# A change to a kernel

A Trainium2 kernel in raw Bass. Each change is traced through the code before it is run; then its result is given, and at the end why.

## The inputs

From the reference program:

~~~python
D_MODEL = 1024
BATCH = 1
SEQ = 512
DEPTH = 1
GRID_W = 64
PLE_DIM = 256
ATT_HEADS = 8
ATT_KV_HEADS = 2
HEAD_DIM = 128
Q_BLOCK = 128
ROPE_THETA = 10000.0
DN_HEADS = 8
DN_DK = 128
DN_DV = 128
CONV_K = 5
CHUNK = 64
EPS = 1e-6
ATT_W = ATT_HEADS * HEAD_DIM
KV_W = ATT_KV_HEADS * HEAD_DIM
DN_KW = DN_HEADS * DN_DK
DN_VW = DN_HEADS * DN_DV
IN_SIZES = (ATT_W, KV_W, KV_W, ATT_W,
            DN_KW, DN_KW, DN_VW, 2 * DN_HEADS, 2 * DN_HEADS, DN_VW,
            D_MODEL, D_MODEL)
IN_W = ATT_W + 2 * KV_W + ATT_W + 2 * DN_KW + DN_VW + 4 * DN_HEADS + DN_VW + 2 * D_MODEL
CTX_LEN = 256
GLA_HEADS = 4
GLA_DK = 64
GLA_DV = 128
GLA_WIDTH = GLA_HEADS * GLA_DV
GATE_RANK = 16
GATE_NORMALIZER = 16.0
POOL_WINDOWS = (2, 4, 8, 16)
POOL_GROUP = 128
POOL_WIDTH = POOL_GROUP * len(POOL_WINDOWS)
MIX_WIDTH = GLA_WIDTH + POOL_WIDTH
Q_COLS = GLA_HEADS * GLA_DK
K_COLS = GLA_HEADS * GLA_DK
V_COLS = GLA_WIDTH
G_COLS = GLA_WIDTH
A_COLS = 2 * GATE_RANK
OFF_K = Q_COLS
def setup_inputs(seed=0):
    out = dict(first_inputs(seed))
    for name, value in second_inputs(seed + 1).items():
        if name != "x":
            out[name + "_2"] = value
    return out
def setup_inputs(seed=0):
    import zlib
    import numpy as np
    out = dict(_drawn_inputs(seed))
    spreads = {}
    factors = {'q_norm': 7.639,
     'k_norm': 8.0,
     'ple_norm': 3.0,
     'norm1_g_2': 3.633,
     'b_decay_2': 3.991,
     'gla_norm_g_2': 23.201,
     'pool_scale_2': 15.747,
     'dn_norm': 5.037,
     'norm_post': 3.817,
     'norm2_g_2': 8.0}
    for name, (base, spread) in spreads.items():
        noise = np.random.default_rng([zlib.crc32(name.encode()), seed]).standard_normal(out[name].shape)
        drawn = base * np.exp(spread * noise) if base else spread * noise
        out[name] = __import__('jax').numpy.asarray(drawn.astype(out[name].dtype))
    for name, factor in factors.items():
        out[name] = (out[name] * factor).astype(out[name].dtype)
    return out
~~~

## The kernel

This version passes the check below. Parts that the changes do not touch are left out, as marked.

~~~python
from contextlib import ExitStack
import numpy as np
import concourse.bass as bass
from concourse import mybir
F32 = mybir.dt.float32
U32 = mybir.dt.uint32
ALU = mybir.AluOpType
ACT = mybir.ActivationFunctionType
AXX = mybir.AxisListType.X
P = 128
SEQ, DM = 512, 1024
NT = SEQ // P
KC = DM // P
EPS = 1e-6
HD = 128
NH, NKV = 8, 2
# ... lines 17 to 21 left out
NTC = CTX // P
CH2 = 64
H2, DK2, DV2 = 4, 64, 128
# ... lines 25 to 35 left out
CK = 64
NCK = SEQ // CK
C_ID, C_ONE = 0, 128
# ... lines 39 to 41 left out
C_BLE = C_DG + CK
C_BGE, C_BGT, C_BLT = C_BLE + P, C_BLE + 2 * P, C_BLE + 3 * P
C_EPS = C_BLE + 4 * P
# ... lines 45 to 48 left out
C_SEL = C_REV + EPG
C_N = C_SEL + 32
V_PRE, V_DN, V_N1, V_N2, V_GLA, V_PS, V_BADA, V_C, V_CC = 0, 8, 9, 17, 25, 26, 30, 78, 86
V_N = 94
# ... lines 53 to 99 left out
class Lane:
    def __init__(self, eng, chain):
        self.eng, self.chain = eng, chain
        self.raised, self.followed = {}, {}
        self.i, self.per, self.at = None, {}, None
    def value(self, table, sem):
        n = table[sem]
        if self.i is None or not self.per.get((id(table), sem), 0):
            return n
        return self.i * self.per[(id(table), sem)] + n
    def did(self, ins, sem=None, also=()):
        sem = self.chain if sem is None else sem
        ins.then_inc(sem, 1)
        self.raised[sem] = self.raised.get(sem, 0) + 1
# ... lines 114 to 122 stand in the diff
    def need(self, sem, n=1):
        self.followed[sem] = self.followed.get(sem, 0) + n
        self.eng.wait_ge(sem, self.value(self.followed, sem))
    def enter(self, i, raised, followed):
        self.i = i
        self.per = {}
        for s, n in raised.items():
            self.raised.setdefault(s, 0)
            self.per[(id(self.raised), s)] = n
# ... lines 132 to 134 left out
        self.at = (dict(self.raised), dict(self.followed))
    def leave(self, turns):
        for table, before in ((self.raised, self.at[0]), (self.followed, self.at[1])):
            for s in table:
                per = self.per.get((id(table), s), 0)
                assert table[s] - before.get(s, 0) == per, (s, table[s] - before.get(s, 0), per)
                table[s] = before.get(s, 0) + turns * per
        self.i, self.per = None, {}
def build(nc, a, out, dumps):
    ctx = ExitStack()
    with ctx:
        def sb(name, *shape):
            return ctx.enter_context(nc.sbuf_tensor(name, [P, *shape], F32))
        def sem(name):
            return ctx.enter_context(nc.semaphore(name))
        const = sb("const", C_N)
        ident = const[:, C_ID:C_ID + P]
        ones = const[:, C_ONE:C_ONE + P]
# ... lines 153 to 156 left out
        blk = [const[:, C_BLE:C_BLE + P], const[:, C_BGE:C_BGE + P]]
        blk_rest = [const[:, C_BGT:C_BGT + P], const[:, C_BLT:C_BLT + P]]
        eps = const[:, C_EPS:C_EPS + 1]
        eps128 = const[:, C_EPS + 1:C_EPS + 2]
        one = const[:, C_EPS + 2:C_EPS + 3]
        fold = const[:, C_SEL:C_SEL + 32]
        wslot01 = sb("wslot01", 2, KC * WC)
        cols = sb("cols", V_N)
# ... lines 165 to 181 left out
        top = [0]
        def at(off, *shape):
            n = int(np.prod(shape))
            assert off + n <= ARENA, (off, n)
            top[0] = off + n
            v = arena[:, off:off + n]
            if len(shape) == 1:
                return v
            names = "abcde"[:len(shape)]
            return v.rearrange(f"p ({' '.join(names)}) -> p {' '.join(names)}",
                               **{k: s for k, s in zip(names[1:], shape[1:])})
        K = 256
        hT = at(0, KC, SEQ)
        mixT = at(16 * K, KC, SEQ)
        B = 32 * K
# ... lines 197 to 228 left out
        top[0] = D + 16 * K
# ... lines 230 to 246 left out
        assert top[0] <= 32 * K
# ... lines 248 to 251 left out
        assert top[0] <= D + 16 * K
# ... lines 253 to 270 left out
        g2T = at(B + 8 * K, H2, SEQ)
        catT = at(B + 16 * K, KC, SEQ)
        k2 = at(B + 48 * K, NT + NTC, 256)
        v2 = at(top[0], NT + NTC, 512)
# ... lines 275 to 277 left out
        bdec = at(top[0], 512)
        wpool = at(top[0], len(WINDOWS), P)
        gtrow = at(top[0], DM)
        la_at = top[0]
        la = at(top[0], NT + NTC, 512)
        G = top[0]
        pm = at(G, 2, NT, SEQ)
        pmT = at(top[0], 2, SEQ)
# ... lines 286 to 291 stand in the diff
        swork = at(top[0], 2, 2, 2, P)
        qb = at(0, 2, 2, SEQ)
        kb = at(8 * K, 2, 2, SEQ)
        sprev = at(16 * K, 2, 2, 8, P)
        wo23 = [at(la_at, KC, WC), at(kst_at, KC, WC)]
# ... lines 297 to 302 stand in the diff
        yacc = x3n
        h3T = h2T
        rowf = at(B + 16 * K, DM)
        rowg = at(B + 20 * K, DM)
        xg = at(16 * K, 2, DM)
        lg = at(16 * K, NT, 4 + NE)
        rgrp = at(top[0], 3, NT, NG)
        rexp = at(top[0], NT, NE)
# ... lines 311 to 322 left out
        assert top[0] <= 24 * K
# ... lines 324 to 348 left out
        assert top[0] <= after_ygat
        top[0] = after_ygat
# ... lines 351 to 362 left out
        pss = ctx.enter_context(nc.psum_tensor("pss", [P, 4, 512], F32))
# ... lines 364 to 374 left out
        s = {n: sem(n) for n in names}
        for n in """mix_kept kk_ready bx_ready be_ready bn_ready bsub_ready rhs_ready ex_ready e_ready cc_ready z_ready
                tte_ready tt_ready vb_ready r_ready vn_ready kdec_ready st_ready o_ready at_pre at_ready sum_ready qs_ready tap_ready rk_in rk_out bt_ready""".split():
            s[n] = sem(n)
        for k in range(4):
            s["ld_w", k] = sem(f"ld_w{k}")
        for k in range(2):
            s["ld_pm", k] = sem(f"ld_pm{k}")
            s["ld_win", k] = sem(f"ld_win{k}")
            s["ld_wout", k] = sem(f"ld_wout{k}")
            s["ygat_ready", k] = sem(f"ygat_ready{k}")
# ... lines 386 to 422 left out
        for key, col, n in (("k2", O2_K, 256), (("v2", 0), O2_V, 256), (("v2", 1), O2_V + 256, 256), ("q2", O2_Q, 256),
# ... lines 424 to 429 left out
        slot_of, before, turn_of, last = [], [], [], {}
        for end, many in slot_group:
            start = len(slot_of)
            for n in range(start, end):
                k = (n - start) % many
                slot_of.append(k)
                before.append(last.get(k, (-1, 0))[0])
                turn_of.append(last.get(k, (-1, 0))[1] + 1)
# ... lines 438 to 450 left out
        for i in range(NH * NT + 2):
# ... lines 452 to 454 left out
                steps.append(("turn", i - 2))
                if (i - 2) % NT == NT - 1:
                    steps.append(("head", (i - 2) // NT))
            if i in (2, 11, 16, 25):
                steps.append(("ada_rows", i))
            if i in (4, 13, 18, 27):
                steps.append(("ada_turn", i))
            if i in (6, 8, 20, 22):
# ... lines 463 to 469 stand in the diff
            return V_CONV + j + (j >= 2) + (j > 12) + (j > 18)
        def step_of(n):
            return (0, n) if n < NCK // 2 else (1, NCK - 1 - n)
        def chunk(q, x):
            c = NCK - 1 - q if x else q
            return slice(c * CK, (c + 1) * CK)
        HX = [slice(0, CK), slice(CK, P)]
        def off_block(g, x):
            lower = x == g
            i, j = (32, 0) if lower else (0, 32)
            return slice(x * CK + i, x * CK + i + 32), slice(x * CK + j, x * CK + j + 32), j, i
        def coef(v, g, q, h, n=1):
            c = g * 32 + q * 8 + h
            return v[:, c:c + n]
        def tap(j, k):
            c = k * 24 + ((j + 8) % 16 if j < 16 else j)
            return ccols[:, c:c + 1]
        def spread(v, n=P):
            return v.unsqueeze(2).broadcast_to([P, v.shape[1], n])
        def over(v, m):
# ... lines 490 to 495 stand in the diff
                c = (3 if n < 4 else 7) - c
            return (NT if n < 4 else 0) + c // 2, c % 2
        def chunk_col(d, n):
            t, u = chunk_at(d, n)
            return 2 * t + u
        def state_at(d, m2, n):
            if n < 4:
                return swork[:, n % 2, d, m2, :]
            if n == 12:
                return None
            t, u = chunk_at(d, n)
            return sprev[:, d, m2, 2 * t + u, :]
        def scale_rows(eng, L, V, g):
            for x in range(2):
                o = inv_N[HX[x], g, :, :]
                b = inv_b[HX[x], g, :]
                rows_ = b.unsqueeze(2).broadcast_to([CK, 32, 32]) if x == g else b.unsqueeze(1).broadcast_to([CK, 32, 32])
                L.did(V.tensor_tensor(o, o, rows_, ALU.mult))
# ... lines 514 to 517 left out
        def eliminate(L, V, g, j):
            m, w = 31 - j, j + 1
            t = inv_p[g][:, 0:m * w].rearrange("p (i c) -> p i c", c=w)
            L.did(V.tensor_tensor(t, inv_N[:, g, j + 1:32, j:j + 1].broadcast_to([P, m, w]),
                                  inv_X[:, g, j:j + 1, 0:w].broadcast_to([P, m, w]), ALU.mult))
# ... lines 523 to 526 left out
        def _(sp):
            issued = [0]
            def load(dst, src, name):
                sp.dma_start(dst, src).then_inc(s[name], 16)
            def stream_to(key):
                while True:
                    n = issued[0]
                    k, src, _, _ = weights[n]
                    if before[n] >= 0:
                        sp.wait_ge(s["w_used"], before[n] + 1)
                    sp.dma_start(slot_view(n), src).then_inc(s["ld_w", slot_of[n]], 16)
# ... lines 538 to 544 left out
            def rows(dst, row, src, n):
                sp.dma_start(dst[row:row + n, :], src.rearrange("(r n) -> r n", n=P)).then_inc(s["ld_vecs"], 16)
# ... lines 547 to 647 left out
        def _(pe):
            L = Lane(pe, None)
            jobs = {"v": 0, "s": 0}
            banks = {"v": psv, "s": pss}
            at_slot = [0]
            mm, tr = nc.tensor.matmul, nc.tensor.transpose
            def bank(r):
                n = jobs[r]
                if n >= 4:
                    pe.wait_ge(s["free_" + r], n - 3)
                jobs[r] += 1
                return banks[r][:, n % 4, :]
# ... lines 660 to 693 left out
            def turn_chunks(v):
# ... lines 695 to 698 left out
                m.then_inc(s["full_s"], 1)
# ... lines 700 to 703 left out
            def ada_rows():
                w = slot(("ada", ada[0]))
                strips(bank("s"), csilu, w, WC).then_inc(s["full_s"], 1)
                used()
                ada[0] += 1
            def ada_turn():
# ... lines 710 to 714 left out
                m.then_inc(s["full_s"], 1)
# ... lines 716 to 732 left out
            strips(bank("s"), w, hT, SEQ).then_inc(s["full_s"], 1)
            used()
            for t in range(NT):
                if t == 1:
# ... lines 737 to 741 left out
                    m.then_inc(s["full_v"], 1)
# ... lines 743 to 757 left out
            for what, i in steps:
                h, t = divmod(i, NT)
                if what == "scores":
                    mm(bank("s"), qkT[:, h, t * P:(t + 1) * P], qkT[:, NH + h // (NH // NKV), :], start=True,
                       stop=True).then_inc(s["full_s"], 1)
# ... lines 763 to 769 left out
                elif what == "head":
                    L.need(s["pT_ready"], NT)
                    kv = 1280 + (i // (NH // NKV)) * HD
                    product(bank("s"), [(atok[:, k, kv:kv + HD], pT[:, i % 2, k, :]) for k in range(NT)])\
                        .then_inc(s["full_s"], 1)
# ... lines 775 to 792 left out
            def grow(n):
                pe.wait_ge(s["rhs_ready"], n + 1)
                mm(bank("v"), same, dRG[:, n % 2, :, :].rearrange("p h f -> p (h f)"), start=True, stop=True)\
                    .then_inc(s["full_v"], 1)
            def key_query(n):
                g, q = step_of(n)
                o = bank("v")
                for h in range(NH):
                    for x in range(2):
                        ck = chunk(q, x)
                        m = mm(o[HX[x], h * CK:(h + 1) * CK], kT[:, h, ck], qT[:, h, ck], start=True, stop=True)
                m.then_inc(s["full_v"], 1)
            def off_first(n):
# ... lines 806 to 814 left out
                m.then_inc(s["full_s"], 1)
            def off_second(n):
# ... lines 817 to 823 left out
                m.then_inc(s["full_s"], 1)
# ... lines 825 to 832 left out
            def new_values(n, hg):
# ... lines 834 to 843 left out
                m.then_inc(s["full_s"], 1)
            def key_values(n, hg):
# ... lines 846 to 851 left out
                for x in range(2):
                    m[x].then_inc(s["full_v"], 1)
            def intra(n, hg):
# ... lines 855 to 861 left out
                m.then_inc(s["full_v"], 1)
            for j in range(24 + 2):
                if j == 2:
# ... lines 865 to 872 left out
                    m.then_inc(s["full_v"], 1)
# ... lines 874 to 881 left out
                if 0 <= i < 16:
# ... lines 883 to 887 left out
                    m.then_inc(s["full_s"], 1)
# ... lines 889 to 891 left out
                if j in KK_AT:
                    pe.wait_ge(s["silu_ready"], NH)
                    for q in KK_AT[j]:
                        o = bank("s")
                        for h in range(NH):
                            for x in range(2):
                                ck = chunk(q, x)
                                m = mm(o[HX[x], h * CK:(h + 1) * CK], kT[:, h, ck], kT[:, h, ck], start=True, stop=True)
                        m.then_inc(s["full_s"], 1)
# ... lines 901 to 1023 left out
            for src, n in ((h2T, SEQ), (hcT, CTX)):
                strips(bank("v"), w, src, n).then_inc(s["full_v"], 1)
            used()
            for b in range(2):
# ... lines 1028 to 1031 left out
                if b == 0:
                    pe.wait_ge(s["ld_small"], 16 * 10)
                    L.need(s["a2_ready"], 2)
                    for t in range(NT + NTC):
                        mm(bank("v"), a2T[:, t * P:(t + 1) * P], wdec, start=True, stop=True)\
                            .then_inc(s["full_v"], 1)
            L.need(s["p2_ready"], 2 * NT)
            for g in range(4 + 1):
                if g < 4:
                    pe.wait_ge(s["ld_pm", g % 2], 16 * (g // 2 + 1))
                    o = bank("v")
                    product(o, [(p2[:, k, g * P:(g + 1) * P], pm[:, g % 2, k, :]) for k in range(NT)])\
                        .then_inc(s["full_v"], 1)
                    pe.drain().then_inc(s["pool_used"], 1)
                if g >= 1:
                    L.need(s["mT_ready"])
                    o = bank("s")
                    mm(o, wpool[:, g - 1, :], pmT[:, (g - 1) % 2, :], start=True, stop=True)\
                        .then_inc(s["full_s"], 1)
            phase(5)
            L.need(s["la_ready"], NT + NTC)
            for d in range(2):
                for m2 in range(2):
                    col = d * 256 + m2 * P
                    o = bank("s")
                    for t in range(NT):
                        m = mm(o[:, t * P:(t + 1) * P], la[:, t, col:col + P], blk[d], start=True, stop=True)
                    m.then_inc(s["full_s"], 1)
                    o = bank("s")
                    for t in range(NTC):
                        m = mm(o[:, t * P:(t + 1) * P], la[:, NT + t, col:col + P], blk[d], start=True, stop=True)
                    m.then_inc(s["full_s"], 1)
            for t in range(NT + NTC):
                o = bank("s")
                for d in range(2):
                    m = mm(o[:, d * 256:(d + 1) * 256], blk_rest[d], la[:, t, d * 256:(d + 1) * 256],
                           start=True, stop=True)
                m.then_inc(s["full_s"], 1)
            L.need(s["kst_ready"], NT + NTC)
            L.need(s["k2_ready"])
            for n in range(12):
# ... lines 1073 to 1093 stand in the diff
                    m = mm(o[:, c * P:(c + 1) * P], mod[:, 16 + c0 + c, 0:1].broadcast_to([P, P]), ident,
                           start=True, stop=True)
# ... lines 1096 to 1119 stand in the diff
            def logits(t):
                L.need(s["h3_ready"])
                L.need(s["half_ready"])
                token_tile("v", wrt, t, h3T, 0, NG + NE)
# ... lines 1124 to 1133 stand in the diff
                    m = mm(first[b][:, 0:WC], catT[:, c, 0:P], wo2[b][:, c, :], start=False, stop=(c == 3))
                m.then_inc(s["full_v"], 1)
            for t in range(1, NT):
                for b in range(4):
                    token_tile("v", wo2[b], t, catT)
                turn_x3(t - 1)
                if t >= 2:
                    logits(t - 2)
# ... lines 1142 to 1145 left out
            for c0 in (0, 4):
                o = bank("v")
                for c in range(4):
                    m = mm(o[:, c * P:(c + 1) * P], mod[:, 40 + c0 + c, 0:1].broadcast_to([P, P]), ident,
                           start=True, stop=True)
                m.then_inc(s["full_v"], 1)
            L.need(s["picked_ready"])
            o = bank("v")
            mm(o[:, 0:NT * NE], const[:, C_LT:C_LT + P], picked.rearrange("p t n -> p (t n)"), start=True, stop=False)
            ahead = before_t.rearrange("p t n -> p (t n)")
            mm(o[:, 0:NT * NE], ones, ahead[:, 0:NT * NE], start=False, stop=True)
            mm(o[:, NT * NE:(NT + 1) * NE], ones, ahead[:, NT * NE:], start=True, stop=True)\
                .then_inc(s["full_v"], 1)
            o = bank("v")
            for t in range(NT):
                L.need(s["table_ready"])
                for k in range(2):
                    slots = tok_at[:, t, k, :, :].rearrange("p r (i x) -> p (r i) x", x=2)
                    for x in range(2):
                        m = mm(o[x * CAP:(x + 1) * CAP, 0:ROUNDS * NP], rplaced[:, 2 * t + k, :], slots[:, :, x],
                               start=(t == 0 and k == 0), stop=(t == NT - 1 and k == 1))
            m.then_inc(s["full_v"], 1)
            pe.wait_ge(s["xg_k0"], 16)
            def turn_xg(o, k, h):
                for c in range(4):
                    m = tr(o[:, c * P:(c + 1) * P], xg[:, k, h * 4 + c::KC], ident)
                m.then_inc(s["full_v"], 1)
            for h in range(2):
                turn_xg(bank("v"), 0, h)
            v0, s0 = jobs["v"], jobs["s"]
            assert s0 % 4 == S_MOE, s0
            rounds = rounds_of(pe)
            with pe.Fori(0, rounds * (NP // 2)) as i:
                nv, ns = [0], [0]
                def vbank():
                    k = nv[0]
                    nv[0] += 1
                    pe.wait_ge(s["free_v"], i * 8 + (v0 + k - 3))
                    return psv[:, (v0 + k) % 4, :]
                def sbank():
                    k = ns[0]
                    ns[0] += 1
                    pe.wait_ge(s["free_s"], i * 4 + (s0 + k - 3))
                    return pss[:, (s0 + k) % 4, :]
                for k in range(2):
# ... lines 1191 to 1197 left out
                    m.then_inc(s["full_s"], 1)
# ... lines 1199 to 1206 left out
                    m.then_inc(s["full_s"], 1)
                    pe.wait_ge(s["ld_wout", k], i * 32 + 32)
                    pe.wait_ge(s["hidT_ready"], i * 2 + (k + 1))
                    for c0 in (0, 512):
# ... lines 1211 to 1215 left out
                        m.then_inc(s["full_v"], 1)
                    pe.drain().then_inc(s["wout_used"], 1)
        @block.scalar
        def _(act):
            L = Lane(act, s["chain_s"])
            seen = [0]
            A = nc.scalar.activation
            def full():
                L.need(s["full_s"])
                seen[0] += 1
                return pss[:, (seen[0] - 1) % 4, :]
            def evict(dst, n, sig, func=ACT.Copy, **kw):
                b = full()
                src = b[:, 0:n]
                if len(dst.shape) == 3:
                    src = src.rearrange("p (a b) -> p a b", b=dst.shape[2])
                L.did(A(dst, src, func, **kw), s[sig] if sig else None, [s["free_s"]])
# ... lines 1233 to 1246 left out
            def turned(dst, t, gains, shifts):
                b = full()
                for c in range(4, KC):
                    o, src = dst[:, c, t * P:(t + 1) * P], b[:, (c - 4) * P:(c - 3) * P]
                    g = gains[:, c:c + 1]
                    if shifts is None:
                        ins = A(o, src, ACT.Copy, scale=g)
                    else:
                        ins = A(o, src, ACT.Identity, scale=g, bias=shifts[:, c:c + 1])
# ... lines 1256 to 1329 left out
            def off_second(n):
# ... lines 1331 to 1333 left out
                for x in range(2):
                    _, jb, _, ic = off_block(g, x)
                    L.did(A(dTT[jb, n % 2, :, ic:ic + 32], b[jb, 0:256].rearrange("p (h n) -> p h n", h=NH), ACT.Copy,
                            scale=-1.0), s["tt_ready"] if x else None, [s["free_s"]] if x else [])
            for j in range(24 + 2):
                if j < 24:
                    act.wait_ge(s["full_v"], conv_job(j) + 1)
# ... lines 1341 to 1365 left out
                if j < 24:
                    L.need(s["conv_ready"])
                    dst = kT[:, j, :] if j < 8 else qT[:, j - 8, :] if j < 16 else cst[:, j % 2, :]
# ... lines 1369 to 1375 left out
            for n in range(NCK):
# ... lines 1377 to 1385 left out
                if n:
                    for hg in range(2):
# ... lines 1388 to 1390 left out
                        for h in range(hg * 4, hg * 4 + 4):
                            o = dQS[:, h, :] if g else oacc[:, q, h, :]
                            ins = A(o, b[:, (h % 4) * HD:(h % 4 + 1) * HD], ACT.Copy, scale=coef(co_eG, g, q, h))
# ... lines 1394 to 1423 left out
            for t in range(NT):
                b = full()
                L.did(A(x1T[:, 4:8, t * P:(t + 1) * P], by4(b), ACT.Copy), None, [s["half_ready"], s["free_s"]])
            for b in range(4):
                for t in range(NT):
                    evict(sg[:, t, b * WC:(b + 1) * WC], WC, "sg_ready", ACT.Sigmoid)
# ... lines 1430 to 1435 left out
            for t in range(NTC):
                evict(k2[:, NT + t, :], 256, None)
            for t in range(NT):
                act.wait_ge(s["x1_ready"], NT + t + 1)
                L.did(A(sg[:, NT - 1, :], x1[:, t, :], ACT.Square, accum_out=ss[:, 32 + t:33 + t]))
            L.did(A(ss[:, 32:32 + NT], ss[:, 32:32 + NT], ACT.Sqrt, bias=eps, scale=1.0 / DM), s["rs_out"])
# ... lines 1442 to 1444 left out
            for t in range(NT):
                evict(k2[:, t, :], 256, None)
            for j in range(2):
                evict(k2T[:, j, :], SEQ, "k2_ready")
            for j in range(2):
                evict(q2T[:, j, :], SEQ, "k2_ready", ACT.Copy, scale=DK2 ** -0.5)
            for j in range(4):
                evict(g2T[:, j, :], SEQ, "k2_ready", ACT.Silu)
            for t in range(NT + NTC):
                L.need(s["absz_ready"])
                L.did(A(zabs[t], zabs[t], ACT.Exp, scale=-1.0))
            for t in range(NT + NTC):
                L.did(A(zabs[t], zabs[t], ACT.Ln, bias=one), s["lz_ready"])
            for g in range(4):
                b = full()
                L.did(A(catT[:, 4 + g, :], b, ACT.Copy, scale=cols[:, V_PS + g:V_PS + g + 1]), s["cat_ready"], [s["free_s"]])
            phase(5)
            for n in range(4):
                d, m2 = divmod(n, 2)
                b = full()
                if n >= 2:
                    act.wait_ge(s["qb_ready"], n - 1)
                L.did(A(eb[:, n % 2, :], b, ACT.Exp, scale=1.0 / GATE_NORM))
                L.did(A(enb[:, n % 2, :], b, ACT.Exp, scale=-1.0 / GATE_NORM))
                ends = b.rearrange("p (c i) -> p c i", i=CH2)[:, :, CH2 - 1 if d == 0 else 0]
                L.did(A(dec2[:, d, m2, 0:8], ends, ACT.Exp, scale=1.0 / GATE_NORM), s["bexp_ready"], [s["free_s"]])
                b = full()
                ends = b[:, 0:CTX].rearrange("p (c i) -> p c i", i=CH2)[:, :, CH2 - 1 if d == 0 else 0]
                L.did(A(dec2[:, d, m2, 8:12], ends, ACT.Exp, scale=1.0 / GATE_NORM), s["bexp_ready"], [s["free_s"]])
# ... lines 1474 to 1490 stand in the diff
                    turned(h3T, t - 1, gain[:, 16:24], mod[:, 24:32, 0])
                root(ss[:, t:t + 1])
            turned(h3T, NT - 1, gain[:, 16:24], mod[:, 24:32, 0])
            L.need(s["lg_ready"])
            L.did(A(lexp, lexp, ACT.Exp), s["lexp_ready"])
            q0 = seen[0]
            act.sem_inc(s["st_y0"], 16)
            act.sem_inc(s["st_y1"], 16)
            rounds = rounds_of(act)
            with act.Fori(0, rounds) as r:
                act.wait_ge(s["combined"], r + 1)
                with act.Fori(0, NP // 2) as ir:
                    i = r * (NP // 2) + ir
                    L.enter(i, {s["sil_ready"]: 2, s["hidT_ready"]: 2, s["free_s"]: 2, s["chain_s"]: 4},
                            {s["full_s"]: 4, s["sil_used"]: 2, s["yb_ready"]: 2})
                    for k in range(2):
                        L.need(s["full_s"])
                        L.need(s["sil_used"])
                        L.did(A(sil[:, k, :], pss[:, (q0 + 2 * k) % 4, 0:DE], ACT.Silu), None, [s["sil_ready"]])
                        L.need(s["full_s"])
                        L.did(A(hidT[:, k, :, :], pss[:, (q0 + 2 * k + 1) % 4, 0:2 * P].rearrange("p (c n) -> p c n", c=2),
                                ACT.Copy), None, [s["hidT_ready"], s["free_s"]])
# ... lines 1513 to 1515 left out
            for t in range(NT):
                act.wait_ge(s["x3_ready"], NT + t + 1)
                L.did(A(ygat[:, 0, t, :], x3[:, t, :], ACT.Square, accum_out=ss[:, t:t + 1]), s["sq_ready"])
                L.did(A(ss[:, t:t + 1], ss[:, t:t + 1], ACT.Sqrt, bias=eps, scale=1.0 / DM), s["rs_out"])
        @block.gpsimd
        def _(pool):
# ... lines 1522 to 1526 left out
            def rows(n):
# ... lines 1528 to 1530 left out
                L.did(TT(dRG[:, n % 2, :, :], spread(coef(co_g, g, q, 0, NH), CK), over(tri64[g], NH), ALU.mult),
                      s["rhs_ready"])
            def diagonal(n):
# ... lines 1534 to 1537 left out
                src = TT32[:, g, q * 8:(q + 1) * 8, :].unsqueeze(2).broadcast_to([P, NH, 2, 32])
                m = diag32.rearrange("p (a n) -> p a n", a=2).unsqueeze(1).broadcast_to([P, NH, 2, 32])
# ... lines 1540 to 1636 left out
        def _(dve):
            L = Lane(dve, s["chain_v"])
            seen = [0]
            V = nc.vector
            def full():
                L.need(s["full_v"])
                seen[0] += 1
                return psv[:, (seen[0] - 1) % 4, :]
# ... lines 1645 to 1653 left out
            def mul(o, x, y, *sig):
                L.did(V.tensor_tensor(o, x, y, ALU.mult), *sig)
            def add(o, x, y, *sig):
                L.did(V.tensor_tensor(o, x, y, ALU.add), *sig)
            def scale(o, x, c, *sig):
# ... lines 1659 to 1678 left out
            for t in range(NT):
# ... lines 1680 to 1690 left out
                sq4 = sqA.rearrange("p h (u n) -> p u h n", u=2)
# ... lines 1692 to 1698 left out
            L.did(V.tensor_copy(gb[:, :, :], b[:, 0:NT * 32].rearrange("p (t n) -> p t n", t=NT)), s["free_v"])
            for i in range(NH * NT + 1):
                if i < NH * NT:
                    dve.wait_ge(s["full_s"], score_job[i] + 1)
# ... lines 1703 to 1825 left out
            for n in range(NCK):
                g, q = step_of(n)
                more = n + 1 < NCK
                if n:
                    for hg in range(2):
                        dve.wait_ge(s["vb_ready"], 2 * n + hg + 1)
                        b = full()
                        for h in range(hg * 4, hg * 4 + 4):
                            ins = V.scalar_tensor_tensor(dVB[:, h, :], b[:, (h % 4) * HD:(h % 4 + 1) * HD],
# ... lines 1835 to 1844 left out
                if more:
                    for hg in range(2):
                        for x in range(2):
# ... lines 1848 to 1853 left out
                            for h in range(hg * 4, hg * 4 + 4):
                                v = state[:, d, h, :]
                                ins = V.scalar_tensor_tensor(v, v, coef(co[:, 6 + x, :], g, q, h),
# ... lines 1857 to 1943 left out
                L.did(V.tensor_copy(v2[:, NT + t, 0:256], b[:, 0:256]), s["free_v"])
            L.need(s["rs_out"])
            L.did(V.reciprocal(ss[:, 32:32 + NT], ss[:, 32:32 + NT]))
            phase(4)
            for t in range(NT):
                scale(xn[:, t, :], x1[:, t, :], ss[:, 32 + t:33 + t], s["x2_ready"])
            for t in range(NT):
                turned(h2T, t, gain[:, 0:8], mod[:, 0:8, 0], "h2_ready")
            for b2 in range(2):
                for t in range(NT + (NTC if b2 else 0)):
                    b = full()
                    L.did(V.tensor_copy(v2[:, t, b2 * 256:(b2 + 1) * 256], b[:, 0:256]), s["free_v"])
            for c0, n in ((0, SEQ), (SEQ, CTX)):
                b = full()
                L.did(V.tensor_copy(a2T[:, c0:c0 + n], b[:, 0:n]), s["a2_ready"], [s["free_v"]])
            for b2 in range(2):
                for t in range(NT):
                    b = full()
                    L.did(V.tensor_copy(p2[:, t, b2 * 256:(b2 + 1) * 256], b[:, 0:256]), s["p2_ready"],
                          [s["free_v"]])
                if b2 == 0:
                    dve.wait_ge(s["ld_small"], 16 * 10)
                    for t in range(NT + NTC):
                        z = la[:, t, :]
                        b = full()
                        add(z, b, bdec, s["free_v"])
                        L.did(V.scalar_tensor_tensor(zabs[t], z, -1.0, z, ALU.mult, ALU.max), s["absz_ready"])
            for g in range(4):
                b = full()
                if g >= 2:
                    dve.wait_ge(s["cat_ready"], g - 1)
                L.did(V.tensor_copy(pmT[:, g % 2, :], b), s["mT_ready"], [s["free_v"]])
# ... lines 1976 to 1981 left out
            for n in range(4):
                d, m2 = divmod(n, 2)
                L.need(s["bexp_ready"], 2)
                mul(qb[:, d, m2, :], q2T[:, m2, :], eb[:, n % 2, :])
                mul(kb[:, d, m2, :], k2T[:, m2, :], enb[:, n % 2, :], s["qb_ready"])
            for t in range(NT + NTC):
                L.need(s["kexp_ready"])
                kv = kst[:, t, :].rearrange("p (d n) -> p d n", d=2)
                mul(kv, kv, k2[:, t, :].unsqueeze(1).broadcast_to([P, 2, 256]), s["kst_ready"])
            L.did(V.memset(swork[:, 0, :, :, :], 0.0))
            for n in range(12):
# ... lines 1993 to 2023 stand in the diff
                turned(h3T, t, gain[:, 16:24], mod[:, 24:32, 0], "h3_ready")
            def logits(t):
                b = full()
                L.did(V.tensor_copy(lg[:, t, :], b[:, 0:NG + NE]), s["free_v"])
            for t in range(NT):
                for b2 in range(4):
                    cs = slice(b2 * WC, (b2 + 1) * WC)
                    b = full()
                    mul(tmp, b[:, 0:WC], gtrow[:, cs], s["free_v"])
# ... lines 2033 to 2041 left out
                scale(x3n[:, t, :], x3[:, t, :], ss[:, t:t + 1], s["x3_ready"])
# ... lines 2043 to 2047 left out
            scale(rthr, iota[:, 1:ROUNDS], float(CAP))
            def along(v, m):
                return v.unsqueeze(2).broadcast_to([P, v.shape[1], m])
            def first_largest(hot, at_, v, most, tmp):
# ... lines 2052 to 2054 left out
                mul(tmp, tmp, over(rev[:, 0:n], NT))
# ... lines 2056 to 2060 left out
            ghot_e = ghot.unsqueeze(3).broadcast_to([P, NT, NG, EPG])
            by_group = rexp.rearrange("p t (g e) -> p t g e", g=NG)
            mul(by_group, lg[:, :, 4:36].rearrange("p t (g e) -> p t g e", g=NG), ghot_e)
            L.did(V.tensor_reduce(rin, rexp.rearrange("p t (g e) -> p t e g", g=NG), AXX, ALU.add))
            first_largest(rhot[:, 0], at1, rin, e1, rtmp)
            L.did(V.scalar_tensor_tensor(rin, rhot[:, 0], -1e30, rin, ALU.mult, ALU.add))
# ... lines 2067 to 2090 left out
                L.did(V.tensor_copy(rowg[:, c0:c0 + 512], b), s["free_v"])
# ... lines 2092 to 2106 left out
            L.did(V.tensor_reduce(tmax[:, 2:3], b[:, NT * NE:(NT + 1) * NE], AXX, ALU.max), s["free_v"])
# ... lines 2108 to 2134 left out
            with dve.Fori(0, rounds) as r:
# ... lines 2136 to 2153 left out
                for t in range(NT):
                    if t % 2 == 0:
                        dve.wait_ge(s["ygat_ready", t // 2], r * (32 * NT // 2) + 32 * NT // 2)
                    for k in range(2):
                        ins = V.scalar_tensor_tensor(yacc[:, t, :], ygat[:, k, t, :], ewt[:, t, k:k + 1],
                                                     yacc[:, t, :], ALU.mult, ALU.add)
                        ins.then_inc(s["yacc_ready"], 1)
# ... lines 2161 to 2185 left out
~~~

## The check

Each version is built for the chip and then run in the instruction-level simulator with its race detector on. The run must end, and the outputs must be finite and agree with the reference within bounds. A version can fail by a data race, a semaphore race, a deadlock, NaN or inf, wrong values, a read of memory that it has not written, or a refusal by the build. The simulator fills memory that was never written with NaN and refuses most reads of bytes that still belong to an earlier tile.

## Change 1, to the kernel above

~~~diff
--- before.py
+++ after.py
@@ -114,9 +114,10 @@
         self.eng.wait_ge(sem, self.value(self.raised, sem))
         for s in also:
             self.raise_(s)
-    def go(self, ins):
-        ins.then_inc(self.chain, 1)
-        self.raised[self.chain] = self.raised.get(self.chain, 0) + 1
+    def go(self, ins, sem=None):
+        sem = self.chain if sem is None else sem
+        ins.then_inc(sem, 1)
+        self.raised[sem] = self.raised.get(sem, 0) + 1
     def raise_(self, sem, n=1):
         self.raised[sem] = self.raised.get(sem, 0) + n
         self.eng.sem_inc(sem, n)
@@ -286,6 +287,8 @@
         top[0] = G + 2048
         kst_at = top[0]
         kst = at(top[0], NT + NTC, 512)
+        sq4 = at(top[0], H2, SEQ)
+        top[0] -= H2 * SEQ
         eb = at(top[0], 2, SEQ)
         enb = at(top[0], 2, SEQ)
         dec2 = at(top[0], 2, 2, 12)
@@ -297,6 +300,7 @@
         scm01, scm23 = at(G, 4, SEQ), at(B + 66 * K, 4, SEQ)
         scm = [scm01[:, n] for n in range(4)] + [scm23[:, n] for n in range(4)]
         zab = at(24 * K, 4, 512)
+        rr = zab[:, 0]
         zabs = [zab[:, n] for n in range(4)] + [at(B + 16 * K, 2, 512)[:, n] for n in range(2)]
         x3 = x1
         x3n = at(B, NT, DM)
@@ -463,7 +467,7 @@
                 steps.append(("gate", 4 + (6, 8, 20, 22).index(i)))
         S_ATT = 2 + 4 + 24 + 1 + 12 + 4 + 16
         score_job = {i: S_ATT + n for n, (what, i) in enumerate(steps) if what == "scores"}
-        S_MOE = 3
+        S_MOE = 0
         KK_AT = {8: (0, 1), 9: (2, 3)}
         V_CONV = 4 + 1 + 8
         def conv_job(j):
@@ -490,6 +494,7 @@
             return v.unsqueeze(1).broadcast_to([P, m, v.shape[1]])
         def by4(v):
             return v.rearrange("p (h n) -> p h n", h=4)
+        S_NORM = 364
         def chunk_at(d, n):
             c = n if n < 4 else n - 4
             if d:
@@ -1073,21 +1078,24 @@
                 for d in range(2):
                     t, u = chunk_at(d, n)
                     o = bank("v")
+                    tok = slice(u * CH2, (u + 1) * CH2)
                     for m2 in range(2):
-                        m = mm(o[:, m2 * 256:(m2 + 1) * 256],
-                               kst[u * CH2:(u + 1) * CH2, t, d * 256 + m2 * P:d * 256 + (m2 + 1) * P],
-                               v2[u * CH2:(u + 1) * CH2, t, m2 * 256:(m2 + 1) * 256], start=True, stop=True)
+                        for hh in range(2):
+                            h = 2 * m2 + hh
+                            m = mm(o[HX[hh], m2 * P:(m2 + 1) * P], kst[tok, t, d * 256 + h * 64:d * 256 + (h + 1) * 64],
+                                   v2[tok, t, h * P:(h + 1) * P], start=True, stop=True)
                     m.then_inc(s["full_v"], 1)
-                if n < 2 * H2:
-                    h, d = divmod(n, 2)
-                    m2, hp = h // 2, slice((h % 2) * 64, (h % 2) * 64 + 64)
+                if n % 2 == 0 and n < 2 * H2:
+                    m2, d = divmod(n // 2, 2)
                     if n == 0:
                         L.need(s["qb_ready"], 4)
-                    o = bank("v")
+                    o = [bank("v"), bank("v")]
                     for t in range(NT):
                         tk = slice(t * P, (t + 1) * P)
-                        m = mm(o[:, tk], kb[hp, d, m2, tk], qb[hp, d, m2, tk], start=True, stop=True)
-                    m.then_inc(s["full_v"], 1)
+                        m = [mm(o[hh][:, tk], kb[HX[hh], d, m2, tk], qb[HX[hh], d, m2, tk], start=True, stop=True)
+                             for hh in range(2)]
+                    for hh in range(2):
+                        m[hh].then_inc(s["full_v"], 1)
             for c0 in (0, 4):
                 o = bank("v")
                 for c in range(4):
@@ -1096,24 +1104,21 @@
                 m.then_inc(s["full_v"], 1)
             L.need(s["sc_ready"], 2 * H2)
             L.need(s["sprev_ready"])
-            for h in range(H2 + 1):
-                if h < H2:
-                    m2, hp = h // 2, slice((h % 2) * 64, (h % 2) * 64 + 64)
-                    o = bank("s")
-                    for d in range(2):
+            for m2 in range(2):
+                o = [bank("s"), bank("s")]
+                for d in range(2):
+                    for hh in range(2):
+                        h = 2 * m2 + hh
                         for t in range(NT):
                             tk = slice(t * P, (t + 1) * P)
-                            mm(o[:, tk], v2[:, t, h * P:(h + 1) * P], scm[2 * h + d][:, tk],
+                            mm(o[hh][:, tk], v2[:, t, h * P:(h + 1) * P], scm[2 * h + d][:, tk],
                                start=(d == 0 and t == 0), stop=False, skip_group_check=True)
-                        for c in range(8):
-                            ck = slice(c * CH2, (c + 1) * CH2)
-                            m = mm(o[:, ck], sprev[hp, d, m2, c, :], qb[hp, d, m2, ck], start=False,
-                                   stop=(d == 1 and c == 7), skip_group_check=True)
-                    m.then_inc(s["full_s"], 1)
-                if h >= 1:
-                    L.need(s["sq2_ready"])
-                    o = bank("s")
-                    mm(o, ones, eb[:, (h - 1) % 2, :], start=True, stop=True).then_inc(s["full_s"], 1)
+                    for c in range(8):
+                        ck = slice(c * CH2, (c + 1) * CH2)
+                        m = [mm(o[hh][:, ck], sprev[HX[hh], d, m2, c, :], qb[HX[hh], d, m2, ck], start=False,
+                                stop=(d == 1 and c == 7), skip_group_check=True) for hh in range(2)]
+                for hh in range(2):
+                    m[hh].then_inc(s["full_s"], 1)
             wo2 = [slot(("wo2", 0)), slot(("wo2", 1))] + wo23
             pe.wait_ge(s["ld_small"], 16 * 12)
             pe.wait_ge(s["ld_wrt"], 32)
@@ -1124,10 +1129,21 @@
             def turn_x3(t):
                 L.need(s["x3_ready"])
                 turn_features(x3n[:, t, :])
+            L.need(s["sq2_ready"], H2)
+            o = bank("s")
+            for h in range(H2):
+                m = mm(o[h * 32:(h + 1) * 32, :], ones[:, 0:32], sq4[:, h, :], start=True, stop=True)
+            m.then_inc(s["full_s"], 1)
             first = [bank("v") for _ in range(4)]
             for b in range(4):
                 for c in range(4, KC):
                     mm(first[b][:, 0:WC], catT[:, c, 0:P], wo2[b][:, c, :], start=(c == 4), stop=False)
+            L.need(s["o2_ready"])
+            assert jobs["s"] == S_NORM, jobs["s"]
+            for h in range(H2):
+                hq = slice(h * 32, (h + 1) * 32)
+                mm(bank("s"), fold[hq, 0:1].broadcast_to([32, P]), rr[hq, :], start=True, stop=True)\
+                    .then_inc(s["full_s"], 1)
             L.need(s["cat_ready"], 8)
             for b in range(4):
                 for c in range(4):
@@ -1474,17 +1490,13 @@
             for t in range(NT + NTC):
                 evict(kst[:, t, :], 512, "kexp_ready", ACT.Exp, scale=1.0 / GATE_NORM)
             L.need(s["qb_ready"], 4)
-            for h in range(H2 + 1):
-                if h < H2:
-                    b = full()
-                    L.did(A(eb[:, h % 2, :], b, ACT.Square), s["sq2_ready"])
-                    L.did(A(catT[:, h, :], b, ACT.Copy), s["rt2_ready"], [s["free_s"]])
-                if h >= 1:
-                    b = full()
-                    if h >= 3:
-                        act.wait_ge(s["o2_ready"], h - 2)
-                    L.did(A(enb[:, (h - 1) % 2, :], b, ACT.Sqrt, bias=eps, scale=1.0 / DV2), s["rt2_ready"],
-                          [s["free_s"]])
+            for h in range(H2):
+                b = full()
+                L.did(A(sq4[:, h, :], b, ACT.Square), s["sq2_ready"])
+                L.did(A(catT[:, h, :], b, ACT.Copy), s["rt2_ready"], [s["free_s"]])
+            evict(rr, SEQ, "rt2_ready", ACT.Sqrt, bias=eps, scale=1.0 / DV2)
+            L.need(s["full_s"], H2)
+            seen[0] += H2
             act.sem_inc(s["phase"])
             for t in range(NT):
                 if t:
@@ -1993,31 +2005,34 @@
                 for d in range(2):
                     b = full()
                     c = chunk_col(d, n)
-                    for m2 in range(2):
-                        src = state_at(d, m2, n)
-                        dst = state_at(d, m2, n + 1)
-                        if dst is None:
-                            continue
-                        for hh in range(2):
-                            hp = slice(hh * 64, hh * 64 + 64)
-                            L.did(V.scalar_tensor_tensor(dst[hp, :], src[hp, :], dec2[hp, d, m2, c:c + 1],
-                                                         b[hp, m2 * 256 + hh * P:m2 * 256 + (hh + 1) * P],
-                                                         ALU.mult, ALU.add))
-                    L.raise_(s["free_v"])
-                if n < 2 * H2:
-                    b = full()
-                    mul(by4(scm[n]), by4(b), over(blk[n % 2], 4), s["sc_ready"], [s["free_v"]])
+                    if n == 11:
+                        L.raise_(s["free_v"])
+                        continue
+                    ins = [V.scalar_tensor_tensor(state_at(d, m2, n + 1), state_at(d, m2, n), dec2[:, d, m2, c:c + 1],
+                                                  b[:, m2 * P:(m2 + 1) * P], ALU.mult, ALU.add) for m2 in range(2)]
+                    L.go(ins[0])
+                    if d:
+                        L.did(ins[1], s["free_v"])
+                    else:
+                        L.go(ins[1], s["free_v"])
+                if n % 2 == 0 and n < 2 * H2:
+                    m2, d = divmod(n // 2, 2)
+                    for hh in range(2):
+                        b = full()
+                        mul(by4(scm[2 * (2 * m2 + hh) + d]), by4(b), over(blk[d], 4), s["sc_ready"], [s["free_v"]])
             L.raise_(s["sprev_ready"])
             for c0 in (0, 512):
                 b = full()
                 L.did(V.tensor_copy(gtrow[:, c0:c0 + 512], b), s["free_v"])
             for h in range(H2):
-                L.need(s["rt2_ready"], 3 if h == 0 else 2 if h < H2 - 1 else 1)
-                r = enb[:, h % 2, :]
-                L.did(V.reciprocal(r, r))
-                mul(r, r, catT[:, h, :])
-                L.did(V.scalar_tensor_tensor(catT[:, h, :], r, cols[:, V_GLA:V_GLA + 1], g2T[:, h, :],
-                                             ALU.mult, ALU.mult), s["o2_ready"], [s["cat_ready"]])
+                L.need(s["rt2_ready"])
+                o = catT[:, h, :]
+                L.did(V.scalar_tensor_tensor(o, o, cols[:, V_GLA:V_GLA + 1], g2T[:, h, :], ALU.mult, ALU.mult))
+            L.need(s["rt2_ready"])
+            L.did(V.reciprocal(rr, rr), s["o2_ready"])
+            for h in range(H2):
+                dve.wait_ge(s["full_s"], S_NORM + H2)
+                mul(catT[:, h, :], catT[:, h, :], pss[:, (S_NORM + h) % 4, :], s["cat_ready"], [s["free_s"]])
             L.did(V.memset(zero, 0.0))
             tmp = scm01[:, 0, 0:WC]
             def turned_x3(t):
~~~

### Trace

1. The hunks, in order.
   - `Lane.go` gains an optional semaphore.
   - `sq4` is placed over `eb`/`enb`, and `rr = zab[:, 0]`.
   - `S_MOE` goes from 3 to 0, and `S_NORM = 364` is new.
   - PE: the state product is written in two column halves of one v bank. Scores come in pairs at even n.
   - PE: mixing runs per head pair in two s banks. The norm sum uses one s bank, four quadrants. Four broadcast matmuls follow.
   - ACT: squares go into `sq4`, one root into `rr`, and four s jobs are skipped.
   - DVE: full-height state updates, gains before the norm, reciprocal of `rr`, and a multiply from `pss` that raises `cat_ready` and `free_s`.

2. Space. After `kst`, `sq4` takes H2*SEQ = 4*512 = 2048 elements. `top[0] -= H2 * SEQ` restores the offset, and `eb` and `enb` take 1024 + 1024, the same range. `wo23[1]` starts at `kst_at` and, with 256-column strips (four cover DM), takes 2048 of kst's 3072 elements, so it stops before `sq4`. ACT overwrites `eb`/`enb` only after `L.need(s["qb_ready"], 4)`, and each such increment is on the `kb` product, after the `qb` product was waited for. The DVE body has its own local `sq4`, and the added DVE lines do not use the name.

3. `rr` lies at 24K = 6144..6655. `sprev` lies at 4096..8191, so `rr` covers `sprev[:, 1, 0, 0:4]`. Can ACT write it before PE has read those states? `evict(rr, ...)` waits for the sum job, issued after every mixing matmul. The Trainium skill's TensorE page says matmuls complete in program order, so the reads are over. Closed.

4. State products. For n=0, d=0, chunk 0 is context tile 4, u=0, `tok`=0:64. The four matmuls write partitions 0-63 and 64-127, columns 0-127 and then 128-255. All have the same row tile (u is fixed in a bank), so no two row tiles meet there. Each start flag clears bits only; nothing accumulates. Row 64*hh+i, column m2*128+j holds head 2*m2+hh, matching `b[:, m2*P:(m2+1)*P]` and the state's partition halves.

5. State updates. At n=0 memset has filled `swork[:, 0]`; the updates write `swork[:, 1]`. At n=3 they write sprev. At n=11 both banks are merely released. With d=0 there is no wait, only `go`. Does n+1 read a state still being written? With d=1, `L.did(ins[1], s["free_v"])` waits for its own, later increment; VectorE's queue is strict FIFO, so the d=0 updates precede it. The d=0 release sits on the second of two instructions reading the bank. `sprev_ready` follows n=10's wait, and n=11 writes nothing. Whether any other engine raises `free_v` is in lines left out; existing copies wait on it in the same form.

6. Scores. n=0,2,4,6 give (m2,d) = (0,0),(0,1),(1,0),(1,1), two v banks each: eight jobs, matching eight products on DVE. n=0 writes `scm[0]`, `scm[2]`; n=6 writes `scm[5]`, `scm[7]`. The mask `blk[d]` agrees with the index 2*h+d. `o[0]` is written only from row half 0 and `o[1]` only from half 1, in different banks. Both increments come from PE in order. `sc_ready` reaches 8.

7. Mixing. Each pair uses two s banks. In each, d=0,t=0 starts; the rest accumulate or overwrite cleared columns. The final matmul per bank carries `full_s`, in the order heads 0,1 then 2,3. ACT makes `sq4` and `catT` for them in that order. PE waits `sq2_ready` 4.

8. Counts. The old s jobs here were 8; the new ones are 4+1+4 = 9, so 3 becomes 4 mod 4 = 0. `S_NORM`=364 is X+5, so X=359. The old end with four later turns is 359+8+4=371, mod 4 = 3, the old constant. The new end is 372, mod 4 = 0. ACT consumes 4+1 and skips 4. The DVE bank (364+h)%4 = h matches job 364+h, and the wait 368 is the count after all four.

9. Norm arithmetic. `ones[:, 0:32]` fills each 32-row quadrant h with head h's square sum, four column tiles of one bank. The root uses eps and 1/DV2. Broadcast uses 32 partitions at 32*h, legal row starts, into separate banks. With `fold[p, j]` one where p mod 32 = j, column 0 picks one row. The contents of `fold` are left out. DVE's multiply has one PSUM input.

10. DVE's last multiply uses `cat_ready` as its primary semaphore. ACT already raised it four times, while DVE's lane counts from zero, so waits for 1..4 pass at once and `raise_(s["free_s"])` can fire before the multiply finishes. Does PE then overwrite the pss bank under a read? Its next s job is 368 in `turn_x3`, after `L.need(s["cat_ready"], 8)`. Reaching 8 takes all four multiply-attached increments beyond ACT's four. That line orders both the bank reuse and the catT reads. ACT's increments precede the `rt2_ready` that DVE waited for, so these waits are not ambiguous.

11. Order of `free_s`. Job 367 waits for 364, all raised by ACT's side. DVE's four arrive only after `full_s` 368, and before the x3 work that PE awaits for job 368. No increments compete.

12. Deadlock. Four v banks in `first` need the gtrow copies released; DVE does these before `rt2_ready`. The broadcasts need `o2_ready`, from the root, from the sum, all earlier on PE. The sum now stands after the wo2 slots, `ld_small` and `ld_wrt` waits, while ACT's `sem_inc(s["phase"])` comes after the broadcasts. Were one of those loads gated on that phase increment, a cycle would form. The SP lines are left out, so nothing printed shows that gate. `o2_ready` is now raised once and consumed once; the old ACT wait on it is gone.

13. Forecast weighing. No printed line gives a certain fault. The riskiest new access is DVE's read of pss with an early `free_s`, closed by PE's `L.need(s["cat_ready"], 8)`. The residual doubt is the load gating in unseen lines. A pass is expected.

Verdict before the run: it passes the check (chance of passing: 80 in 100).

### Result

The version passed the check. It also gave the right result on a Trainium2 chip.

## Why change 1 passed

A near version failed with a semaphore race:

~~~text
SemaphoreRace: DVE (I-10443) increments semaphore 107:free_s from 364 to 365 and is not ordered after PE (I-5087)'s wait for it >= 364, which can be met by Activation (I-7566) (incremented it to 364) and also by this update: on hardware the wait may pass after either.
~~~

From that version to this one:

~~~diff
--- before.py
+++ after.py
@@ -2032,5 +2032,5 @@
             L.did(V.reciprocal(rr, rr), s["o2_ready"])
             for h in range(H2):
-                dve.wait_ge(s["full_s"], S_NORM + h + 1)
+                dve.wait_ge(s["full_s"], S_NORM + H2)
                 mul(catT[:, h, :], catT[:, h, :], pss[:, (S_NORM + h) % 4, :], s["cat_ready"], [s["free_s"]])
             L.did(V.memset(zero, 0.0))
~~~

The place most likely to break is the hand-over of `free_s` from ACT to DVE. The four broadcasts are s jobs 364 to 367. `bank` makes PE wait for `free_s` >= n - 3, so the fourth, n = 367, waits for 364. ACT's root supplies that increment through `[s["free_s"]]`. DVE then adds the next four with its multiplies.

The near version let multiply h start at `S_NORM + h + 1`. Multiply 0 therefore needed only `full_s` 365, the first broadcast. Its increment "from 364 to 365" was not ordered after PE's wait for 364. The message names exactly that pair, with Activation as the other source; that PE I-5087 belongs to the fourth broadcast follows from the value 364.

In this version `dve.wait_ge(s["full_s"], S_NORM + H2)` asks for 368. That count is reached only when all four broadcasts are complete, so PE has passed its wait for 364 before DVE touches `free_s`. The deciding rule comes from the message: an increment that could also meet a wait must be ordered after it. Being ordered after the increments that the wait counted would also do.

DVE's own waits on `cat_ready` 1 to 4 pass early, on ACT's four increments. PE's `L.need(s["cat_ready"], 8)` still needs all four increments attached to multiplies before later work.

The trace in hindsight. The forecast was right. Step 11 decided it: job 367 waits for 364 and DVE's increments come only after `full_s` 368. Step 8's counts, 359 + 5 = 364 and an end of 372, recompute correctly.

Step 1 is false in "written in two column halves of one v bank": the products fill columns 0-127 and 128-255, two quarters of a 512-column bank, as step 4 has it.

Step 13 ranked the early `free_s` release as riskiest, while the near run shows the handed-over wait to be the delicate place. Steps 9, 10 and 12 rested partly on left-out lines: the contents of `fold`, the body of `turn_features`, and the gating of the loads. The pass and the right chip result settle the `fold` values and the absence of a load cycle.

To carry over. When a change moves the release of PSUM banks from one engine to another, find the last wait that the old engine's increments are meant to satisfy, and check that the new engine's first increment is ordered after that wait or after the increments that it counts, not merely after its own bank is full.
